# A change to a kernel

A Trainium2 kernel in raw Bass. Each change is traced through the code before it is run; then its result is given, and at the end why.

## The inputs

From the reference program:

~~~python
D_MODEL = 1024
BATCH = 1
SEQ = 256
DEPTH = 2
MIX_WIDTH = D_MODEL
LRU_WIDTH = MIX_WIDTH // 2
LRU_BLOCKS = 8
LRU_BLOCK_DIM = LRU_WIDTH // LRU_BLOCKS
CONV_WIDTH = 4
LRU_C = 8.0
N_HEADS = 8
HEAD_DIM = (MIX_WIDTH - LRU_WIDTH) // N_HEADS
N_KV = 2
Q_PER_KV = N_HEADS // N_KV
NSA_WIDTH = N_HEADS * HEAD_DIM
KV_WIDTH = N_KV * HEAD_DIM
N_BRANCHES = 3
CMP_BLOCK = 32
CMP_STRIDE = 16
SEL_BLOCK = 64
SEL_TOPN = 16
WINDOW = 512
Q_BLOCK = 128
FORCE_BONUS = 1e4
NEG = -1e30
PEER_HEADS = 8
PEER_KEYS = 128
PEER_TOPK = 16
PEER_KEY_DIM = 128
N_EXPERTS = PEER_KEYS * PEER_KEYS
PEER_CHUNK = 512
IN_SPLITS = (LRU_WIDTH, LRU_WIDTH, NSA_WIDTH, KV_WIDTH, KV_WIDTH, KV_WIDTH, KV_WIDTH, KV_WIDTH, KV_WIDTH, N_HEADS * N_BRANCHES)
IN_COLS = sum(IN_SPLITS)
ALPHA = (2 * DEPTH) ** 0.25
BETA = (8 * DEPTH) ** -0.25
LN_EPS = 1e-5
DEPTH_2 = 1
GRID_W = 64
CTX_LEN = 256
EPS = 1e-6
N_MOD = 6
MLA_V = 128
MLA_HEADS = D_MODEL // MLA_V
MLA_NOPE = 128
MLA_ROPE = 64
ROPE_BASE = 10000.0
def setup_inputs(seed=0):
    out = dict(first_inputs(seed))
    for name, value in second_inputs(seed + 1).items():
        if name != "x":
            out[name + "_2"] = value
    return out
def setup_inputs(seed=0):
    import zlib
    import numpy as np
    out = dict(_drawn_inputs(seed))
    spreads = {}
    factors = {'lru_ba': 8.0,
     'lru_bx': 7.646,
     'cmp_pos_k': 7.918,
     'cmpk_b1': 8.0,
     'cmpk_b2': 200.0,
     'cmpv_b1': 3.554,
     'gn_lru_g': 3.535,
     'gn_nsa_g': 3.478,
     'ctx_2': 3.578,
     'norm_mix_g_2': 8.0,
     'mla_q_norm_g_2': 8.0,
     'mla_kv_norm_g_2': 8.0,
     'hg_lb_logits_2': 4.856,
     'hg_norm_g_2': 6.984,
     'norm_ffn_g_2': 16.516,
     'b_router_2': 33.584,
     'b_gate_up_2': 64.0,
     'b_down_2': 200.0,
     'final_norm_g_2': 27.806}
    for name, (base, spread) in spreads.items():
        noise = np.random.default_rng([zlib.crc32(name.encode()), seed]).standard_normal(out[name].shape)
        drawn = base * np.exp(spread * noise) if base else spread * noise
        out[name] = jnp.asarray(drawn.astype(out[name].dtype))
    for name, factor in factors.items():
        out[name] = (out[name] * factor).astype(out[name].dtype)
    return out
~~~

## The kernel

This version passes the check below. Parts that the changes do not touch are left out, as marked.

~~~python
from contextlib import ExitStack
import numpy as np
import concourse.bass as bass
from concourse import mybir
F32 = mybir.dt.float32
BF16 = mybir.dt.bfloat16
F32R = mybir.dt.float32r
U32 = mybir.dt.uint32
I32 = mybir.dt.int32
ALU = mybir.AluOpType
ACT = mybir.ActivationFunctionType
AX = mybir.AxisListType
MUL, ADD, SUB, MAX, MIN, EQ = ALU.mult, ALU.add, ALU.subtract, ALU.max, ALU.min, ALU.is_equal
ALPHA = 4.0 ** 0.25
NSLOT = 3
PIECE = 4096
# ... lines 17 to 24 left out
EXTRA = 15
LEVELS = [64, 32, 16, 8, 4, 2, 1]
C_ID, C_ONE, C_IOTA, C_I16, C_PERM, C_VAL, C_E5, C_E6, C_CB, C_MF, C_MB, C_COS, C_SIN = (
    0, 128, 256, 384, 400, 528, 529, 530, 531, 771, 1027, 1283, 1539)
NC_COLS = 1795
(P_BIN, P_CW, P_CB, P_BA, P_BX, P_LAM, P_POSK, P_POSV, P_B1K, P_B2K, P_B1V, P_GL, P_GN, P_B2V, P_BTOK,
 P_W2K, P_W2V, P_SK, P_WA, P_WX) = (0, 16, 32, 36, 40, 44, 48, 80, 112, 113, 114, 115, 119, 123, 187,
                                    467, 595, 659, 915, 1427)
NP_COLS = 1939
# ... lines 34 to 46 left out
        self.sem, self.at, self.e, self.n, self.known = sem, at, None, 0, {}
    def begin(self, e):
        self.e, self.n, self.known = e, 0, {}
    def wait_ge(self, sem, n):
        if n > self.known.get(sem, 0):
            self.known[sem] = n
            if self.e is not None:
                self.e.wait_ge(sem, n)
    def settle(self, lag):
        self.wait_ge(self.sem, self.n - lag)
    def mark(self, *key):
        self.at.put(key if len(key) > 1 else key[0], self.sem, self.n)
class Tensor(Engine):
# ... lines 60 to 65 left out
    def mm(self, o, pairs):
        n = len(pairs)
        for i, (l, r) in enumerate(pairs):
            self.one(o, l, r, i == 0, i == n - 1, i == n - 1)
    def tr(self, o, src, ident):
        n = src.shape[0]
        if self.e is not None:
            self.e.transpose(o, src, ident[0:n, 0:n]).then_inc(self.sem, 1)
        self.n += 1
class Scalar(Engine):
    def act(self, o, i, f, bias=None, scale=1.0, acc=None):
        self.settle(0)
        kw = {}
        if bias is not None:
            kw["bias"] = bias
        if acc is not None:
            kw["accum_out"] = acc
        if self.e is not None:
            self.e.activation(o, i, f, scale=scale, **kw).then_inc(self.sem, 1)
        self.n += 1
class Vector(Engine):
    def tt(self, o, a, b, op, lag=0):
        self.settle(lag)
        if self.e is not None:
            self.e.tensor_tensor(o, a, b, op).then_inc(self.sem, 1)
        self.n += 1
    def ts(self, o, a, s1, s2, o1, o2, lag=0):
        self.settle(lag)
        if self.e is not None and o2 is None:
            self.e.tensor_scalar(o, a, s1, None, o1).then_inc(self.sem, 1)
        elif self.e is not None:
            self.e.tensor_scalar(o, a, s1, s2, o1, o2).then_inc(self.sem, 1)
        self.n += 1
    def stt(self, o, a, s, b, o1, o2, lag=0):
        self.settle(lag)
        if self.e is not None:
            self.e.scalar_tensor_tensor(out=o, in0=a, scalar=s, in1=b, op0=o1, op1=o2).then_inc(self.sem, 1)
        self.n += 1
# ... lines 104 to 113 left out
    def recip(self, o, i, lag=0):
        self.settle(lag)
        if self.e is not None:
            self.e.reciprocal(o, i).then_inc(self.sem, 1)
        self.n += 1
    def memset(self, o, v, lag=0):
        self.settle(lag)
        if self.e is not None:
            self.e.memset(o, v).then_inc(self.sem, 1)
        self.n += 1
    def scan(self, o, a, b, v, o1, o2, lag=0):
        self.settle(lag)
        if self.e is not None:
            self.e.tensor_tensor_scan(o, a, b, v, o1, o2).then_inc(self.sem, 1)
        self.n += 1
# ... lines 129 to 158 left out
class Sync(Engine):
    def dma(self, dst, src, sem):
        if self.e is not None:
            self.e.dma_start(dst, src).then_inc(sem, 16)
class Slots:
    def __init__(self, bufs, at):
        self.bufs, self.at, self.place = list(bufs), at, {}
        self.restart()
    def restart(self):
        self.n, self.tenant = 0, [None] * len(self.bufs)
    def take(self, *key):
        i = self.n % len(self.bufs)
        self.n += 1
        before, self.tenant[i], self.place[key] = self.tenant[i], key, i
        return self.bufs[i], self.at["back", before] if before else (None, 0)
    def of(self, *key):
        return self.bufs[self.place[key]] if key in self.place else self.bufs[0]
    def back(self, q, *key):
        self.at.put(("back", key), q.sem, q.n)
class Ring:
    def __init__(self, places, at):
        self.places, self.at, self.place = list(places), at, {}
        self.restart(len(places))
    def restart(self, first):
        self.tenant = [None] * (2 * len(self.places))
        self.in_turn(range(first))
    def in_turn(self, places):
        self.n, self.turns = 0, [2 * p + h for p in places for h in range(2)]
    def take(self, cols, *key):
        wide = cols > HALF
        if wide and self.n % 2:
            self.n += 1
        i = self.turns[self.n % len(self.turns)]
        self.n += 1 + wide
        before = [k for k in self.tenant[i:i + 1 + wide] if k]
        self.tenant[i:i + 1 + wide] = [key] * (1 + wide)
        self.place[key] = i
        return i, [self.at["back", k] for k in before]
    def half(self, i):
        return self.places[i // 2][:, i % 2 * HALF:]
    def of(self, *key):
        return self.half(self.place.get(key, 0))
# ... lines 201 to 203 left out
    def back(self, q, *key):
        self.at.put(("back", key), q.sem, q.n)
def bc(ap, axis, n):
    ap = ap.unsqueeze(axis)
    shape = list(ap.shape)
    shape[axis] = n
    return ap.broadcast_to(shape)
def build(nc, d, out):
    with ExitStack() as ctx:
# ... lines 213 to 216 left out
        at = Marks()
        P = Tensor(sem("pe_steps"), at)
        V = Vector(sem("dve_steps"), at)
        A = Scalar(sem("act_steps"), at)
        G = Vector(sem("pool_steps"), at)
        S = Sync(None, at)
        with nc.sbuf_tensor("ring", [128, NSLOT * PIECE], F32) as ring_t:
# ... lines 224 to 226 left out
        xT_t = sb("xT", 2048)
        cst = sb("cst", NC_COLS)
        pp = sb("pp", NP_COLS)
        mq = sb("mq", 64)
        mod_t = sb("mod", 96)
        sc_t = sb("sc", 256)
        mod = mod_t[:, :].rearrange("p (j v) -> p j v", v=2)
        sc = sc_t[:, :].rearrange("p (c r) -> p c r", r=32)
        ARENA = (212800 - 4 * (NSLOT * PIECE + 4096 + NC_COLS + NP_COLS + 416)) // 4 // 8 * 8
        with nc.sbuf_tensor("arena", [128, ARENA], F32) as arena:
# ... lines 237 to 241 left out
        x3 = xtok[:, :].rearrange("p (t n) -> p t n", t=2)
        xT = xT_t[:, :].rearrange("p (c t) -> p c t", c=8)
        top = [0]
        def ar(cols, dt=F32):
            a = top[0]
            top[0] += (cols + 7) // 8 * 8
            assert top[0] <= ARENA, (top[0], ARENA)
            return arena[:, a:a + cols]
        def ar3(a, b):
            return ar(a * b).rearrange("p (a b) -> p a b", a=a)
# ... lines 252 to 254 left out
        ones = cst[:, C_ONE:C_ONE + 128]
        iota = cst[:, C_IOTA:C_IOTA + 128]
        def par(c, n=1):
            return pp[:, c:c + n]
        ring = Ring([ring_t[:, i * PIECE:(i + 1) * PIECE] for i in range(NSLOT)], at)
        s_ring = [sem(f"ring{i}_landed") for i in range(2 * NSLOT)]
        fills = [0] * (2 * NSLOT)
        banks = Slots(bank, at)
        s_landed = {}
        s_out = sem("out_stored")
        def load(src, cols, *key):
            i, before = ring.take(cols, *key)
            load_at(i, before, src, cols, *key)
        def load_at(i, before, src, cols, *key):
            fills[i] += 1
            for s, n in before:
                S.wait_ge(s, n)
            S.dma(ring.half(i)[:, 0:cols], src, s_ring[i])
            at.put(("landed", key), s_ring[i], 16 * fills[i])
        def once(dst, src, *key):
            name = "_".join(str(k) for k in key)
            if name not in s_landed:
                s_landed[name] = sem(f"{name}_landed")
            S.dma(dst, src, s_landed[name])
            at.put(("landed", key), s_landed[name], 16)
# ... lines 280 to 292 left out
        def to_xT_act(tk, *key):
            for a in (0, 4):
                b = banks.of("xT", a, tk, *key)
                A.wait_ge(*at[("xT turned", a, tk, *key)])
# ... lines 297 to 307 left out
        def layer_norm_dve(form, z, ln, st, mv, dst, *key):
            for t in range(2):
# ... lines 310 to 315 left out
                V.wait_ge(*at["landed", ln])
# ... lines 317 to 324 left out
        xpad = ar3(4, 259)
        gT = ar3(4, 256)
        qT = ar3(4, 256)
        kT = ar3(4, 256)
        vtok = ar3(2, 256)
        gates = ar3(2, 24)
        alibi = ar3(8, 256)
        xc = ar3(4, 256)
        lr = ar3(4, 256)
# ... lines 334 to 388 stand in the diff
            P.wait_ge(s, n)
            P.wait_ge(*at["mod rows", j])
            P.tr(b[:, 0:128], mod_rows[j % 2], ident)
            P.mark("mod turned", j)
        def pe_mod(j):
# ... lines 394 to 397 left out
            P.wait_ge(*at["landed", ("w_mod", j)])
# ... lines 399 to 406 left out
        def dve_mod_turn(j):
            b = banks.of("modT", j)
            V.wait_ge(*at["mod turned", j])
            V.tt(mod[:, 4 * j:4 * j + 4, :], b[:, 0:128].rearrange("p (g r) -> p g r", g=4)[:, :, 0:2],
# ... lines 411 to 434 stand in the diff
            if br == 0:
                P.wait_ge(*at["kc", l])
            for g in range(2):
# ... lines 438 to 446 left out
        def pe_turns(l, i):
            tk, br = its[i]
            n_, nt = (15, 1) if br == 0 else (128, tk + 1)
            for kt in range(nt):
                for h0 in (0, 4):
                    b, (s, n) = banks.take("pT", l, i, kt, h0)
                    P.wait_ge(s, n)
                    P.wait_ge(*at["exp", l, i])
                    for h in range(h0, h0 + 4):
                        P.tr(b[0:n_, (h - h0) * 128:(h - h0) * 128 + 128],
                             sbuf[i % 2][:, h, kt * 128:kt * 128 + n_], ident)
# ... lines 458 to 464 stand in the diff
            P.wait_ge(*at["kz", l])
            w1 = ring.of("cmp_w1", l, n_)[:, 0:2048].rearrange("p (j e) -> p j e", j=32)
# ... lines 467 to 480 stand in the diff
            p_ = pbuf[i % 2]
            vo = (br - 1) * 128
# ... lines 483 to 486 left out
            if br == 0:
                P.wait_ge(*at["vc", l])
            for h in range(8):
                g = h // 4
                if br == 0:
                    pairs = [(p_[0:15, 0, h, :], vc[0:15, 64 * g:64 * g + 64])]
                else:
# ... lines 494 to 536 stand in the diff
                b, (s, n) = banks.take("tok", l, tk)
                P.wait_ge(s, n)
# ... lines 539 to 564 stand in the diff
                P.wait_ge(*at["osum", l])
# ... lines 566 to 572 stand in the diff
            lam = par(P_LAM, 4)
            V.wait_ge(*at["landed", ("pp", l)])
            V.ts(sp[:, 0:4], lam, -1.0, None, MUL, None)
            V.tt(sp[:, 4:8], lam, sp[:, 0:4], MIN)
            V.mark("lam", l)
            V.wait_ge(*at["lam exp", l])
# ... lines 579 to 586 left out
            V.tt(sp[:, 20:24], sp[:, 20:24], sp[:, 12:16], MUL)
            V.ts(sp[:, 0:4], sp[:, 0:4], 0.0, None, MAX, None)
            V.tt(sp[:, 20:24], sp[:, 20:24], sp[:, 0:4], ADD)
# ... lines 590 to 598 stand in the diff
            if i >= 2:
                V.wait_ge(*at["s read", l, i - 2])
            for g in range(2):
                for j0 in range(0, 4, per):
# ... lines 603 to 605 left out
                    V.stt(s_[:, h0:h0 + per, 0:nk], b[:, 0:per * nk].rearrange("p (h k) -> p h k", h=per), 0.125,
                          bias[:, h0:h0 + per, :], MUL, ADD)
                    banks.back(V, "s", l, i, g, j0)
            V.red(st[:, 0:8], s_[:, :, 0:nk], MAX, neg=True)
# ... lines 610 to 619 stand in the diff
            b = banks.of("o", l, i)
            o3 = osum[:, tk, :].rearrange("p (h d) -> p h d", h=8)
            V.wait_ge(*at["o", l, i])
            V.tt(o3 if br == 1 else o_tmp, b[:, :].rearrange("p (h d) -> p h d", h=8), bc(st[:, 24:32], 2, 64), MUL)
            banks.back(V, "o", l, i)
            if br != 1:
                V.tt(o3, o3, o_tmp, ADD)
        def dve_add_out(l, k, col, tk, dh):
            zz = mz[:, tk, dh * 512:dh * 512 + 512]
# ... lines 629 to 691 stand in the diff
                        s = slice(64 * g, 64 * g + 64)
# ... lines 693 to 728 stand in the diff
                for c in range(4):
# ... lines 730 to 742 stand in the diff
                A.act(s_[:, h, 0:nk], s_[:, h, 0:nk], ACT.Exp, bias=st[:, h:h + 1], acc=st[:, 8 + h:9 + h])
            A.mark("exp", l, i)
        def act_turns(l, i):
            tk, br = its[i]
            n_, nt = (15, 1) if br == 0 else (128, tk + 1)
            if i >= 2:
                A.wait_ge(*at["o", l, i - 2])
            for kt in range(nt):
                for h0 in (0, 4):
                    A.wait_ge(*at["p turned", l, i, kt, h0])
                    A.act(pbuf[i % 2][0:n_, kt, h0:h0 + 4, :],
# ... lines 754 to 813 stand in the diff
                A.act(sqb, osum[:, tk, :], ACT.Square, acc=ss[:, 4 + tk:5 + tk])
            A.act(ss[:, 6:8], ss[:, 4:6], ACT.Sqrt, scale=1.0 / 512, bias=cst[:, C_E5:C_E5 + 1])
            A.mark("nsa rms", l)
            layer_norm_act(m_mv, "mix", l)
# ... lines 818 to 825 stand in the diff
        e16 = ar(512).bitcast(BF16).rearrange("p (c n d) -> p c n d", c=2, d=2)
        keys16 = ar(64).bitcast(BF16)
# ... lines 828 to 902 left out
        def pe_stage1(l, c):
            P.wait_ge(*at["landed", ("u", l, c // 2)])
            if c >= 2:
                P.wait_ge(*at["gelu", l, c - 2])
# ... lines 907 to 917 left out
        def pe_build(l, n):
# ... lines 919 to 921 left out
            P.wait_ge(*at["gates hot", l, n])
# ... lines 923 to 940 left out
        def pe_peer(l):
            after_stage(P, "mix", l)
            route_banks.restart()
            for j in range(4):
                P.wait_ge(*at["landed", ("wq", l, j)])
# ... lines 946 to 1040 left out
        def dve_gate(l, n):
            q, t0 = n // 16, n % 16 * 16
            V.wait_ge(*at["gelu", l, 32 * q + 31])
# ... lines 1044 to 1070 left out
        def dve_add_sum(l, tk, dh):
            ds_ = slice(dh * 512, dh * 512 + 512)
            V.wait_ge(*at["summed", l, tk, dh])
            V.stt(pz[:, tk, ds_], x3[:, tk, ds_], ALPHA, acc[2 * tk + dh][:, :], MUL, ADD)
        def dve_peer(l):
# ... lines 1076 to 1084 left out
            V.wait_ge(*at["gate exp", l])
# ... lines 1086 to 1128 left out
        def act_stage1(l, c):
            A.wait_ge(*at["up", l, c])
            if c >= ROUTED:
                A.wait_ge(*at["gates split", l])
# ... lines 1133 to 1136 left out
        def act_split_u(l, c):
            if c not in turn:
                return
            A.wait_ge(*at["landed", ("u", l, c // 2)])
# ... lines 1141 to 1150 left out
        def act_split_v(l, c):
            A.wait_ge(*at["landed", ("vt", l, c // 2)])
# ... lines 1153 to 1156 left out
        def act_peer(l):
# ... lines 1158 to 1160 left out
            for j in range(4):
                for hf in range(2):
                    A.wait_ge(*at["q", l, j, hf])
# ... lines 1164 to 1180 left out
            A.wait_ge(*at["gate logits", l])
# ... lines 1182 to 1291 left out
        def pe_task(kind, k, ct):
            P.wait_ge(*at["landed", ("w_hg", kind, k)])
# ... lines 1294 to 1305 left out
        def act_task(kind, k, ct):
# ... lines 1307 to 1316 left out
            else:
                if kind == "q" and k:
                    A.wait_ge(*at["unit weighed", 1])
                if kind in ("ga", "gb") and k:
                    A.wait_ge(*at["half", 0])
# ... lines 1322 to 1324 left out
        def sp_mixer():
# ... lines 1326 to 1340 left out
            for name in "PVAG":
                S.wait_ge(*at["attended", name])
# ... lines 1343 to 1357 left out
        def pe_project(n_ct, n_, ndc, rhs, *key):
            P.wait_ge(*at[("landed", key)])
# ... lines 1360 to 1399 left out
        def pe_mixer():
            banks.restart()
            after_stage(P, "peer", 1)
            P.wait_ge(*at["landed", ("qq",)])
# ... lines 1404 to 1415 left out
            P.wait_ge(*at["landed", ("w_kvb",)])
# ... lines 1417 to 1508 left out
            P.wait_ge(*at["half", 1])
            for c in range(8):
                j, ct = c // 4, c % 4
                P.wait_ge(*at["landed", ("w_o2", j)])
# ... lines 1513 to 1535 left out
        def dve_rms(dst, *key):
            V.wait_ge(*at["rms root", *key])
# ... lines 1538 to 1561 left out
        def dve_weigh_level(u, lv):
# ... lines 1563 to 1568 left out
            V.wait_ge(*at["level exp", u, lv])
# ... lines 1570 to 1572 left out
        def dve_keep(u, lv):
            r = units[u][1]
            V.wait_ge(*at["landed", ("hmask",)])
            V.wait_ge(*at["att cleared", u])
# ... lines 1577 to 2197 left out
        def dve_further_blocks():
            cnt, nx, end, beg = [ne[:, i, :] for i in range(4)]
            kk = iota[:, 0:EXTRA]
            ek, st, off = ex[:, 0:EXTRA], ex[:, 16:16 + EXTRA], ex[:, 32:32 + EXTRA]
# ... lines 2202 to 2462 left out
        at.counting = False
        block = ctx.enter_context(nc.Block())
        @block.sync
        def _(e):
# ... lines 2467 to 2470 left out
        def _(e):
# ... lines 2472 to 2474 left out
        def _(e):
# ... lines 2476 to 2478 left out
        def _(e):
# ... lines 2480 to 2482 left out
        def _(e):
# ... lines 2484 to 2498 left out
    for tk in range(2):
# ... lines 2500 to 2526 left out
def _layout(x):
# ... lines 2528 to 2533 left out
    tok = np.concatenate([np.arange(1920, 2048), np.arange(2176, 2328)])
# ... lines 2535 to 2539 left out
    pp = np.zeros((2, 128, NP_COLS), np.float32)
# ... lines 2541 to 2614 left out
~~~

## The check

Each version is built for the chip and then run in the instruction-level simulator with its race detector on. The run must end, and the outputs must be finite and agree with the reference within bounds. A version can fail by a data race, a semaphore race, a deadlock, NaN or inf, wrong values, a read of memory that it has not written, or a refusal by the build. The simulator fills memory that was never written with NaN and refuses most reads of bytes that still belong to an earlier tile.

## Change 1, to the kernel above

~~~diff
--- before.py
+++ after.py
@@ -334,55 +334,58 @@
         ig = ar3(4, 256)
         aa = ar3(4, 256)
         th = ar3(4, 256)
+        rt = ar3(4, 256)
         sp = ar(32)
         ss = ar(16)
         mz = ar3(2, 1024)
         m_lst = ar3(4, 6)
         m_mv = ar3(2, 4)
-        gk = ar(32)
+        gk = [ar(32)[:, 0:30] for _ in range(2)]
         kcT = ar(16)
         vc = ar(128)
         kzs = [ar(32 * 30).rearrange("p (j g c) -> p j g c", j=32, g=2) for _ in range(2)]
         sbuf = [ar3(8, 256) for _ in range(2)]
         pbuf = [ar4(2, 8, 128) for _ in range(2)]
-        sts = [ar(32) for _ in range(2)]
+        sts = [ar(32) for _ in range(6)]
         mod_rows = [ar(128) for _ in range(2)]
         ylT = xpad[:, :, 0:256]
         ynT = qT
-        osum = xc.rearrange("p a b -> p (a b)").rearrange("p (t n) -> p t n", t=2)
-        o_tmp = lr[:, 0:2, :].rearrange("p a b -> p (a b)").rearrange("p (h d) -> p h d", h=8)
+        osum = ar3(2, 512)
+        o_tmp = ar3(8, 64)
         its = [(0, 1), (0, 2), (1, 1), (1, 2), (0, 0), (1, 0)]
         def in_dst(j, ct):
             return [xpad[:, ct, 3:259], gT[:, ct, :], qT[:, ct, :], kT[:, ct, :]][j]
         def mix_before(q, l):
             if l:
                 after_stage(q, "peer", l - 1)
-        def mix_first(q):
-            for k in ("cst", "x", "mq"):
-                q.wait_ge(*at["landed", (k,)])
+        def mix_first(q, l, *names):
+            if l == 0:
+                for k in names:
+                    q.wait_ge(*at["landed", (k,)])
         def sp_mixing(l):
             if l == 0:
                 once(xT, d["xT"].rearrange("(c p) t -> p c t", p=128), "xT")
-            for j in range(4):
-                load(d["w_inA"][l, j], 4096, "w_inA", l, j)
-                if j == 0:
-                    if l:
-                        S.wait_ge(*at["routed", l - 1])
-                    once(pp[:, :], d["pp"][l], "pp", l)
-                    if l == 0:
-                        once(cst[:, :], d["cst"], "cst")
-                        once(x3, d["x"].rearrange("(t p) n -> p t n", p=128), "x")
-                        once(mq[:, :], d["mq"], "mq")
+            load(d["w_inA"][l, 2], 4096, "w_inA", l, 2)
+            if l:
+                S.wait_ge(*at["routed", l - 1])
+            once(pp[:, :], d["pp"][l], "pp", l)
+            if l == 0:
+                once(mq[:, :], d["mq"], "mq")
+            load(d["w_inA"][l, 3], 4096, "w_inA", l, 3)
             load(d["w_inB"][l], 2240, "w_inB", l)
             mix_before(S, l)
             once(alibi, d["alibi"].rearrange("p (h k) -> p h k", h=8), "alibi", l)
+            if l == 0:
+                once(cst[:, :], d["cst"], "cst")
+                once(x3, d["x"].rearrange("(t p) n -> p t n", p=128), "x")
+            for j in range(2):
+                load(d["w_inA"][l, j], 4096, "w_inA", l, j)
+            for i in range(2):
+                load(d["cmp_w1"][l, i], 2048, "cmp_w1", l, i)
             for i in range(6):
                 load(d["w_mod"][6 * l + i], 4096, "w_mod", 6 * l + i)
-                if i < 2:
-                    load(d["cmp_w1"][l, i], 2048, "cmp_w1", l, i)
-                if i == 3:
-                    load(d["w_out"][l, 0], 4096, "w_out", l, 0)
-            load(d["w_out"][l, 1], 4096, "w_out", l, 1)
+            for k in range(2):
+                load(d["w_out"][l, k], 4096, "w_out", l, k)
             load(d["ln"][l, 0].partition_broadcast(128), 2048, "ln1", l)
         def pe_mod_turn(j):
             b, (s, n) = banks.take("modT", j)
@@ -411,24 +414,22 @@
                  bc(mq[:, 16 + 4 * j:20 + 4 * j], 2, 2), ADD)
             banks.back(V, "modT", j)
         def dve_mod(j):
-            if j == 0:
-                V.memset(sc, 0.0)
-                V.mark("sc cleared")
             if j % 6:
                 dve_mod_turn(j - 1)
             V.wait_ge(*at["mod", j])
             V.cp(mod_rows[j % 2], banks.of("mod", j)[:, 0:128])
             V.mark("mod rows", j)
             banks.back(V, "mod", j)
-        def act_mod(j):
-            if j == 0:
+        def act_silu(l):
+            if l == 0:
+                A.wait_ge(*at["landed", ("mq",)])
                 A.wait_ge(*at["sc cleared"])
                 A.act(sc[:, :, 0:2], mq[:, 0:16].rearrange("p (c v) -> p c v", v=2), ACT.Silu)
                 A.mark("silu c")
         def pe_scores(l, i):
             tk, br = its[i]
             nk = 15 if br == 0 else 128 * (tk + 1)
-            per = 4 if br == 0 else 2
+            per = 4 if nk <= 128 else 2
             for j in (2, 3):
                 P.wait_ge(*at["in act", l, j])
                 P.wait_ge(*at["in dve", l, j])
@@ -458,7 +459,6 @@
                     P.mark("p turned", l, i, kt, h0)
             P.mark("s read", l, i)
         def pe_compress(l, n_):
-            w2 = (P_W2K, P_W2V)[n_]
             b, (s, n) = banks.take("cmp", l, n_)
             P.wait_ge(s, n)
             P.wait_ge(*at["landed", ("cmp_w1", l, n_)])
@@ -467,14 +467,16 @@
             P.mm(b[0:64, 0:30], [(w1[:, j, :], kzs[n_][:, j, :, :]) for j in range(32)])
             P.mark("cmp", l, n_)
             ring.back(P, "cmp_w1", l, n_)
+        def pe_compressed(l, n_):
+            w2 = (P_W2K, P_W2V)[n_]
             b, (s, n) = banks.take("cmp2", l, n_)
             P.wait_ge(s, n)
             P.wait_ge(*at["cmp gelu", l, n_])
             if n_ == 0:
-                P.mm(b[:, 0:30], [(pp[0:64, w2:w2 + 128], gk[0:64, 0:30])])
+                P.mm(b[:, 0:30], [(pp[0:64, w2:w2 + 128], gk[0][0:64, :])])
             else:
                 for g in range(2):
-                    P.mm(b[0:15, 64 * g:64 * g + 64], [(gk[0:64, 15 * g:15 * g + 15], pp[0:64, w2:w2 + 64])])
+                    P.mm(b[0:15, 64 * g:64 * g + 64], [(gk[1][0:64, 15 * g:15 * g + 15], pp[0:64, w2:w2 + 64])])
             P.mark("cmp2", l, n_)
         def pe_values(l, i):
             tk, br = its[i]
@@ -494,43 +496,18 @@
                     pairs = [(p_[:, kt, h, :], vtok[:, kt, vo + 64 * g:vo + 64 * g + 64]) for kt in range(tk + 1)]
                 P.mm(b[:, h * 64:h * 64 + 64], pairs)
             P.mark("o", l, i)
-        def pe_project_out(l, k, yT, *made):
-            P.wait_ge(*at[made])
-            P.wait_ge(*at["landed", ("w_out", l, k)])
-            w = ring.of("w_out", l, k)[:, 0:PIECE].rearrange("p (c n) -> p c n", c=4)
-            for tk in range(2):
-                for dh in range(2):
-                    b, (s, n) = banks.take("out", l, k, tk, dh)
-                    P.wait_ge(s, n)
-                    P.mm(b[:, :], [(yT[:, c, tk * 128:tk * 128 + 128], w[:, c, dh * 512:dh * 512 + 512]) for c in range(4)])
-                    P.mark("out", l, k, tk, dh)
-            ring.back(P, "w_out", l, k)
-        def pe_mixing(l):
-            banks.restart()
-            mix_before(P, l)
-            if l == 0:
-                P.wait_ge(*at["landed", ("xT",)])
-                mix_first(P)
-            for j in range(4):
-                P.wait_ge(*at["landed", ("w_inA", l, j)])
-                w = ring.of("w_inA", l, j)[:, 0:PIECE].rearrange("p (c n) -> p c n", c=8)
-                for half in range(2):
-                    b, (s, n) = banks.take("in", l, j, half)
-                    P.wait_ge(s, n)
-                    for k in range(2):
-                        ct = half * 2 + k
-                        P.mm(b[:, k * 256:k * 256 + 256],
-                             [(w[:, dc, ct * 128:ct * 128 + 128], xT[:, dc, :]) for dc in range(8)])
-                    P.mark("in", l, j, half)
+        def pe_in(l, j, half):
+            P.wait_ge(*at["landed", ("w_inA", l, j)])
+            w = ring.of("w_inA", l, j)[:, 0:PIECE].rearrange("p (c n) -> p c n", c=8)
+            b, (s, n) = banks.take("in", l, j, half)
+            P.wait_ge(s, n)
+            for k in range(2):
+                ct = half * 2 + k
+                P.mm(b[:, k * 256:k * 256 + 256], [(w[:, dc, ct * 128:ct * 128 + 128], xT[:, dc, :]) for dc in range(8)])
+            P.mark("in", l, j, half)
+            if half:
                 ring.back(P, "w_inA", l, j)
-                if j == 1:
-                    P.wait_ge(*at["conv", l])
-                    for i, wcol in enumerate((P_WA, P_WX)):
-                        for ct in range(4):
-                            b, (s, n) = banks.take("gate", l, i, ct)
-                            P.wait_ge(s, n)
-                            P.mm(b[:, 0:256], [(par(wcol + 128 * ct, 128), xc[:, ct, :])])
-                            P.mark("gate", l, i, ct)
+        def pe_tok(l):
             P.wait_ge(*at["landed", ("w_inB", l)])
             w = ring.of("w_inB", l)[:, 0:2240].rearrange("p (c n) -> p c n", c=8)
             for tk in range(2):
@@ -539,26 +516,79 @@
                 P.mm(b[:, 0:280], [(xT[:, dc, tk * 128:tk * 128 + 128], w[:, dc, :]) for dc in range(8)])
                 P.mark("tok", l, tk)
             ring.back(P, "w_inB", l)
+        def pe_gates(l):
+            P.wait_ge(*at["conv", l])
+            for i, wcol in enumerate((P_WA, P_WX)):
+                for hf in range(2):
+                    b, (s, n) = banks.take("gate", l, i, hf)
+                    P.wait_ge(s, n)
+                    for k in range(2):
+                        ct = 2 * hf + k
+                        P.mm(b[:, 256 * k:256 * k + 256], [(par(wcol + 128 * ct, 128), xc[:, ct, :])])
+                    P.mark("gate", l, i, hf)
+        def pe_lru_sum(l):
+            b, (s, n) = banks.take("lru sum", l)
+            P.wait_ge(s, n)
+            P.wait_ge(*at["yl", l])
+            for tk in range(2):
+                P.mm(b[:, tk:tk + 1], [(th[:, ct, tk * 128:tk * 128 + 128], ones[:, 0:1]) for ct in range(4)])
+            P.mark("lru sum", l)
+        def pe_project_out(l, k, tk, yT, *made):
+            P.wait_ge(*at[made])
+            P.wait_ge(*at["landed", ("w_out", l, k)])
+            w = ring.of("w_out", l, k)[:, 0:PIECE].rearrange("p (c n) -> p c n", c=4)
+            for dh in range(2):
+                b, (s, n) = banks.take("out", l, k, tk, dh)
+                P.wait_ge(s, n)
+                P.mm(b[:, :], [(yT[:, c, tk * 128:tk * 128 + 128], w[:, c, dh * 512:dh * 512 + 512]) for c in range(4)])
+                P.mark("out", l, k, tk, dh)
+            if tk:
+                ring.back(P, "w_out", l, k)
+        def pe_mixing(l):
+            banks.restart()
+            mix_before(P, l)
+            mix_first(P, l, "xT")
+            for j in (2, 3):
+                for half in range(2):
+                    pe_in(l, j, half)
+            pe_tok(l)
             pe_scores(l, 0)
-            for i in range(6):
-                if i < 5:
-                    pe_scores(l, i + 1)
-                pe_turns(l, i)
-                pe_mod(6 * l + i)
-                if i < 2:
-                    pe_compress(l, i)
-                if i == 1:
-                    b, (s, n) = banks.take("lru sum", l)
-                    P.wait_ge(s, n)
-                    P.wait_ge(*at["yl", l])
-                    for tk in range(2):
-                        P.mm(b[:, tk:tk + 1], [(th[:, ct, tk * 128:tk * 128 + 128], ones[:, 0:1]) for ct in range(4)])
-                    P.mark("lru sum", l)
-                pe_values(l, i)
-                if i == 5:
-                    pe_mod_turn(6 * l + 5)
-                if i == 3:
-                    pe_project_out(l, 0, ylT, "yl", l)
+            pe_scores(l, 1)
+            for half in range(2):
+                pe_in(l, 0, half)
+            mix_first(P, l, "cst")
+            pe_turns(l, 0)
+            pe_turns(l, 1)
+            pe_scores(l, 2)
+            pe_values(l, 0)
+            pe_values(l, 1)
+            pe_gates(l)
+            pe_in(l, 1, 0)
+            pe_scores(l, 3)
+            pe_turns(l, 2)
+            pe_in(l, 1, 1)
+            pe_values(l, 2)
+            pe_turns(l, 3)
+            for n_ in range(2):
+                pe_compress(l, n_)
+            pe_values(l, 3)
+            pe_mod(6 * l)
+            for n_ in range(2):
+                pe_compressed(l, n_)
+            pe_mod(6 * l + 1)
+            pe_scores(l, 4)
+            pe_scores(l, 5)
+            pe_mod(6 * l + 2)
+            pe_turns(l, 4)
+            pe_mod(6 * l + 3)
+            pe_turns(l, 5)
+            pe_values(l, 4)
+            pe_mod(6 * l + 4)
+            pe_values(l, 5)
+            pe_mod(6 * l + 5)
+            pe_lru_sum(l)
+            pe_mod_turn(6 * l + 5)
+            pe_project_out(l, 0, 0, ylT, "yl", l)
             for tk in range(2):
                 b, (s, n) = banks.take("yT", l, tk)
                 P.wait_ge(s, n)
@@ -566,7 +596,9 @@
                 for c in range(4):
                     P.tr(b[:, c * 128:c * 128 + 128], osum[:, tk, c * 128:c * 128 + 128], ident)
                 P.mark("yT", l, tk)
-            pe_project_out(l, 1, ynT, "yn", l)
+            pe_project_out(l, 0, 1, ylT, "yl", l)
+            for tk in range(2):
+                pe_project_out(l, 1, tk, ynT, "yn", l)
             layer_norm_pe(x3, "mix", l)
             end_stage(P, "P", "mix", l)
         def dve_softplus(l):
@@ -590,9 +622,9 @@
             V.ts(sp[:, 20:24], sp[:, 20:24], -8.0, None, MUL, None)
         def dve_scores(l, i):
             tk, br = its[i]
-            s_, st = sbuf[i % 2], sts[i % 2]
+            s_, st = sbuf[i % 2], sts[i]
             nk = 15 if br == 0 else 128 * (tk + 1)
-            per = 4 if br == 0 else 2
+            per = 4 if nk <= 128 else 2
             bias = cst[:, C_CB + tk * 120:C_CB + tk * 120 + 120].rearrange("p (h c) -> p h c", h=8) \
                 if br == 0 else alibi[:, :, 256 - nk:256]
             V.wait_ge(*at["landed", ("alibi", l)])
@@ -610,10 +642,9 @@
             V.mark("max", l, i)
         def dve_values(l, i):
             tk, br = its[i]
-            st = sts[i % 2]
+            st = sts[i]
             V.wait_ge(*at["exp", l, i])
             V.recip(st[:, 16:24], st[:, 8:16])
-            V.wait_ge(*at["gates", l])
             V.tt(st[:, 24:32], st[:, 16:24], gates[:, tk, br:24:3], MUL)
             if br == 0 and tk == 0:
                 V.ts(st[:, 24:32], st[:, 24:32], cst[:, C_VAL:C_VAL + 1], None, MUL, None)
@@ -629,63 +660,16 @@
             V.wait_ge(*at["out", l, k, tk, dh])
             V.stt(zz, banks.of("out", l, k, tk, dh)[:, :], ss[:, col + tk:col + tk + 1], zz, MUL, ADD)
             banks.back(V, "out", l, k, tk, dh)
-        def dve_mixing(l):
-            mix_before(V, l)
-            V.memset(xpad[:, :, 0:3], 0.0)
-            if l == 0:
-                mix_first(V)
-            dve_softplus(l)
-            for j in range(4):
-                b = banks.of("in", l, j, 1)
-                V.wait_ge(*at["in", l, j, 1])
-                for k in range(2):
-                    V.ts(in_dst(j, 2 + k), b[:, k * 256:k * 256 + 256], par(P_BIN + 4 * j + 2 + k), None, ADD, None)
-                V.mark("in dve", l, j)
-                banks.back(V, "in", l, j, 1)
-                if j == 0:
-                    V.wait_ge(*at["in act", l, 0])
-                    for ct in range(4):
-                        for k in range(4):
-                            src = xpad[:, ct, k:k + 256]
-                            wj = par(P_CW + 4 * k + ct)
-                            if k == 0:
-                                V.ts(xc[:, ct, :], src, wj, par(P_CB + ct), MUL, ADD)
-                            else:
-                                V.stt(xc[:, ct, :], src, wj, xc[:, ct, :], MUL, ADD)
-                    V.mark("conv", l)
-                if j == 1:
-                    V.wait_ge(*at["r i", l])
-                    for ct in range(4):
-                        V.ts(lr[:, ct, :], lr[:, ct, :], sp[:, 20 + ct:21 + ct], None, MUL, None)
-                    V.tt(ig, ig, xc, MUL)
-                    V.mark("log a", l)
-                if j == 2:
-                    V.wait_ge(*at["tanh a", l])
-                    V.ts(lr, th, 1.0, None, ADD, None)
-                    V.recip(lr, lr)
-                    V.tt(lr, lr, th, MUL)
-                    V.mark("ratio", l)
-                    V.wait_ge(*at["root", l])
-                    V.tt(ig, ig, th, MUL)
-                    for ct in range(4):
-                        V.scan(xc[:, ct, :], aa[:, ct, :], ig[:, ct, :], 0.0, MUL, ADD)
-                    V.wait_ge(*at["gelu", l])
-                    V.tt(xc, xc, gT, MUL)
-                    V.tt(th, xc, xc, MUL)
-                    for ct in range(4):
-                        V.ts(ylT[:, ct, :], xc[:, ct, :], par(P_GL + ct), None, MUL, None)
-                    V.mark("yl", l)
-            for tk in range(2):
-                b = banks.of("tok", l, tk)
-                V.wait_ge(*at["tok", l, tk])
-                V.tt(vtok[:, tk, :], b[:, 0:256], par(P_BTOK, 256), ADD)
-                V.tt(gates[:, tk, :], b[:, 256:280], par(P_BTOK + 256, 24), ADD)
-                banks.back(V, "tok", l, tk)
-            V.mark("v", l)
-            dve_scores(l, 0)
+        def dve_in(l, j):
+            b = banks.of("in", l, j, 1)
+            V.wait_ge(*at["in", l, j, 1])
+            for k in range(2):
+                V.ts(in_dst(j, 2 + k), b[:, k * 256:k * 256 + 256], par(P_BIN + 4 * j + 2 + k), None, ADD, None)
+            V.mark("in dve", l, j)
+            banks.back(V, "in", l, j, 1)
+        def dve_windows(l):
+            V.wait_ge(*at["in act", l, 3])
             for n in range(2):
-                V.memset(kzs[n], 0.0)
-                V.wait_ge(*at["in act", l, 3])
                 for hf in range(2):
                     win = kT[:, n, hf * 16:hf * 16 + 240].rearrange("p (c j) -> p j c", j=16)
                     for g in range(2):
@@ -693,36 +677,115 @@
                         V.tt(kzs[n][s, hf * 16:hf * 16 + 16, g, :], win[s, :, :],
                              bc(par((P_POSK, P_POSV)[n] + hf * 16, 16), 2, 15)[s, :, :], ADD)
             V.mark("kz", l)
+        def dve_tok(l):
+            for tk in range(2):
+                b = banks.of("tok", l, tk)
+                V.wait_ge(*at["tok", l, tk])
+                V.tt(gates[:, tk, :], b[:, 256:280], par(P_BTOK + 256, 24), ADD)
+                V.tt(vtok[:, tk, :], b[:, 0:256], par(P_BTOK, 256), ADD)
+                banks.back(V, "tok", l, tk)
+            V.mark("v", l)
+        def dve_branch_gates(l):
+            V.wait_ge(*at["branch exp", l])
+            V.ts(gates, gates, 1.0, None, ADD, None)
+            V.recip(gates, gates)
+        def dve_conv(l):
+            V.wait_ge(*at["in act", l, 0])
+            for ct in range(4):
+                for k in range(4):
+                    src = xpad[:, ct, k:k + 256]
+                    wj = par(P_CW + 4 * k + ct)
+                    if k == 0:
+                        V.ts(xc[:, ct, :], src, wj, par(P_CB + ct), MUL, ADD)
+                    else:
+                        V.stt(xc[:, ct, :], src, wj, xc[:, ct, :], MUL, ADD)
+            V.mark("conv", l)
+        def dve_log_a(l):
+            V.wait_ge(*at["r i", l])
+            for ct in range(4):
+                V.ts(lr[:, ct, :], lr[:, ct, :], sp[:, 20 + ct:21 + ct], None, MUL, None)
+            V.mark("log a", l)
+            V.tt(ig, ig, xc, MUL)
+        def dve_ratio(l):
+            V.wait_ge(*at["tanh a", l])
+            V.ts(rt, th, 1.0, None, ADD, None)
+            V.recip(rt, rt)
+            V.tt(rt, rt, th, MUL)
+            V.mark("ratio", l)
+        def dve_recur(l):
+            V.wait_ge(*at["root", l])
+            V.tt(ig, ig, th, MUL)
+            for ct in range(4):
+                V.scan(xc[:, ct, :], aa[:, ct, :], ig[:, ct, :], 0.0, MUL, ADD)
+        def dve_lru_out(l):
+            V.wait_ge(*at["gelu", l])
+            V.tt(xc, xc, gT, MUL)
+            V.tt(th, xc, xc, MUL)
+            for ct in range(4):
+                V.ts(ylT[:, ct, :], xc[:, ct, :], par(P_GL + ct), None, MUL, None)
+            V.mark("yl", l)
+        def dve_compressed(l):
+            b = banks.of("cmp2", l, 0)
+            V.wait_ge(*at["cmp2", l, 0])
+            for g in range(2):
+                s = slice(64 * g, 64 * g + 64)
+                V.ts(kcT[s, 0:15], b[s, 15 * g:15 * g + 15], pp[s, P_B2K:P_B2K + 1], None, ADD, None)
+            V.mark("kc", l)
+            banks.back(V, "cmp2", l, 0)
+            b = banks.of("cmp2", l, 1)
+            V.wait_ge(*at["cmp2", l, 1])
+            V.tt(vc[0:15, :].rearrange("p (g d) -> p g d", g=2), b[0:15, 0:128].rearrange("p (g d) -> p g d", g=2),
+                 bc(pp[0:15, P_B2V:P_B2V + 64], 1, 2), ADD)
+            V.mark("vc", l)
+            banks.back(V, "cmp2", l, 1)
+        def dve_mixing(l):
+            mix_before(V, l)
+            V.memset(xpad[:, :, 0:3], 0.0)
+            for n in range(2):
+                V.memset(kzs[n], 0.0)
+            if l == 0:
+                V.memset(sc, 0.0)
+                V.mark("sc cleared")
+            dve_softplus(l)
+            dve_in(l, 2)
+            dve_windows(l)
+            dve_in(l, 3)
+            dve_tok(l)
+            mix_first(V, l, "cst", "x", "mq")
+            dve_scores(l, 0)
+            dve_scores(l, 1)
+            dve_branch_gates(l)
+            dve_in(l, 0)
+            dve_scores(l, 2)
+            dve_conv(l)
+            dve_values(l, 0)
+            dve_values(l, 1)
             V.ts(mz, x3, ALPHA, None, MUL, None)
-            for i in range(6):
-                if i < 5:
-                    dve_scores(l, i + 1)
-                dve_mod(6 * l + i)
-                if i == 0:
-                    b = banks.of("cmp2", l, 0)
-                    V.wait_ge(*at["cmp2", l, 0])
-                    for g in range(2):
-                        s = slice(64 * g, 64 * g + 64)
-                        V.ts(kcT[s, 0:15], b[s, 15 * g:15 * g + 15], pp[s, P_B2K:P_B2K + 1], None, ADD, None)
-                    V.mark("kc", l)
-                    banks.back(V, "cmp2", l, 0)
-                if i == 1:
-                    b = banks.of("cmp2", l, 1)
-                    V.wait_ge(*at["cmp2", l, 1])
-                    V.tt(vc[0:15, :].rearrange("p (g d) -> p g d", g=2), b[0:15, 0:128].rearrange("p (g d) -> p g d", g=2),
-                         bc(pp[0:15, P_B2V:P_B2V + 64], 1, 2), ADD)
-                    V.mark("vc", l)
-                    banks.back(V, "cmp2", l, 1)
-                    V.wait_ge(*at["lru rms", l])
-                    V.recip(ss[:, 2:4], ss[:, 0:2])
-                dve_values(l, i)
-                if i == 5:
-                    V.mark("osum", l)
-                    dve_mod_turn(6 * l + 5)
-                if i == 3:
-                    for tk in range(2):
-                        for dh in range(2):
-                            dve_add_out(l, 0, 2, tk, dh)
+            dve_log_a(l)
+            dve_scores(l, 3)
+            dve_in(l, 1)
+            dve_ratio(l)
+            dve_values(l, 2)
+            dve_recur(l)
+            dve_values(l, 3)
+            dve_mod(6 * l)
+            dve_compressed(l)
+            dve_mod(6 * l + 1)
+            dve_scores(l, 4)
+            dve_scores(l, 5)
+            dve_lru_out(l)
+            dve_mod(6 * l + 2)
+            dve_mod(6 * l + 3)
+            dve_values(l, 4)
+            dve_mod(6 * l + 4)
+            dve_values(l, 5)
+            V.mark("osum", l)
+            dve_mod(6 * l + 5)
+            V.wait_ge(*at["lru rms", l])
+            V.recip(ss[:, 2:4], ss[:, 0:2])
+            dve_mod_turn(6 * l + 5)
+            for dh in range(2):
+                dve_add_out(l, 0, 2, 0, dh)
             for tk in range(2):
                 b = banks.of("yT", l, tk)
                 V.wait_ge(*at["yT", l, tk])
@@ -730,13 +793,15 @@
                     V.ts(ynT[:, c, tk * 128:tk * 128 + 128], b[:, c * 128:c * 128 + 128], par(P_GN + c), None, MUL, None)
                 banks.back(V, "yT", l, tk)
             V.mark("yn", l)
+            for dh in range(2):
+                dve_add_out(l, 0, 2, 1, dh)
             V.wait_ge(*at["nsa rms", l])
             V.recip(ss[:, 8:10], ss[:, 6:8])
             layer_norm_dve(lambda tk, dh: dve_add_out(l, 1, 8, tk, dh), mz, ("ln1", l), m_lst, m_mv, x3, "mix", l)
             end_stage(V, "V", "mix", l)
         def act_exps(l, i):
             tk, br = its[i]
-            s_, st = sbuf[i % 2], sts[i % 2]
+            s_, st = sbuf[i % 2], sts[i]
             nk = 15 if br == 0 else 128 * (tk + 1)
             A.wait_ge(*at["max", l, i])
             for h in range(8):
@@ -754,60 +819,74 @@
                           banks.of("pT", l, i, kt, h0)[0:n_, :].rearrange("p (h t) -> p h t", h=4), ACT.Copy)
                     banks.back(A, "pT", l, i, kt, h0)
             A.mark("p", l, i)
+        def act_in(l, j):
+            b = banks.of("in", l, j, 0)
+            A.wait_ge(*at["in", l, j, 0])
+            for k in range(2):
+                A.act(in_dst(j, k), b[:, k * 256:k * 256 + 256], ACT.Identity, bias=par(P_BIN + 4 * j + k))
+            A.mark("in act", l, j)
+            banks.back(A, "in", l, j, 0)
+        def act_lru_gates(l):
+            for i, (bcol, dst) in enumerate(((P_BA, lr), (P_BX, ig))):
+                for hf in range(2):
+                    A.wait_ge(*at["gate", l, i, hf])
+                    for k in range(2):
+                        ct = 2 * hf + k
+                        A.act(dst[:, ct, :], banks.of("gate", l, i, hf)[:, 256 * k:256 * k + 256], ACT.Sigmoid, bias=par(bcol + ct))
+                    banks.back(A, "gate", l, i, hf)
+            A.mark("r i", l)
+        def act_decay(l):
+            A.wait_ge(*at["log a", l])
+            A.act(th, lr, ACT.Tanh, scale=-1.0)
+            A.mark("tanh a", l)
+            A.act(aa, lr, ACT.Exp)
+        def act_gelus(l):
+            A.wait_ge(*at["in dve", l, 1])
+            A.act(gT, gT, ACT.Gelu_apprx_tanh)
+            A.mark("gelu", l)
+            for i in range(2):
+                b1 = (P_B1K, P_B1V)[i]
+                A.wait_ge(*at["cmp", l, i])
+                A.act(gk[i][0:64, :], banks.of("cmp", l, i)[0:64, 0:30], ACT.Gelu_apprx_tanh, bias=pp[0:64, b1:b1 + 1])
+                A.mark("cmp gelu", l, i)
+                banks.back(A, "cmp", l, i)
         def act_mixing(l):
             mix_before(A, l)
-            if l == 0:
-                mix_first(A)
             A.wait_ge(*at["landed", ("pp", l)])
             A.wait_ge(*at["lam", l])
             A.act(sp[:, 8:12], sp[:, 4:8], ACT.Exp)
             A.mark("lam exp", l)
-            for j in range(4):
-                b = banks.of("in", l, j, 0)
-                A.wait_ge(*at["in", l, j, 0])
-                for k in range(2):
-                    A.act(in_dst(j, k), b[:, k * 256:k * 256 + 256], ACT.Identity, bias=par(P_BIN + 4 * j + k))
-                A.mark("in act", l, j)
-                banks.back(A, "in", l, j, 0)
-                if j == 1:
-                    A.wait_ge(*at["in dve", l, 1])
-                    A.act(gT, gT, ACT.Gelu_apprx_tanh)
-                    A.mark("gelu", l)
-                    for i, (bcol, dst) in enumerate(((P_BA, lr), (P_BX, ig))):
-                        for ct in range(4):
-                            A.wait_ge(*at["gate", l, i, ct])
-                            A.act(dst[:, ct, :], banks.of("gate", l, i, ct)[:, 0:256], ACT.Sigmoid, bias=par(bcol + ct))
-                            banks.back(A, "gate", l, i, ct)
-                    A.mark("r i", l)
-                    A.wait_ge(*at["log a", l])
-                    A.act(th, lr, ACT.Tanh, scale=-1.0)
-                    A.act(aa, lr, ACT.Exp)
-                    A.mark("tanh a", l)
-                if j == 2:
-                    A.wait_ge(*at["ratio", l])
-                    A.act(th, lr, ACT.Sqrt, scale=2.0)
-                    A.mark("root", l)
+            act_silu(l)
+            act_in(l, 2)
+            act_in(l, 3)
             A.wait_ge(*at["v", l])
-            A.act(gates, gates, ACT.Sigmoid)
-            A.mark("gates", l)
+            A.act(gates, gates, ACT.Exp, scale=-1.0)
+            A.mark("branch exp", l)
             act_exps(l, 0)
-            for i in range(6):
-                act_turns(l, i)
-                if i < 5:
-                    act_exps(l, i + 1)
-                act_mod(6 * l + i)
-                if i < 2:
-                    b1 = (P_B1K, P_B1V)[i]
-                    A.wait_ge(*at["cmp", l, i])
-                    A.act(gk[0:64, 0:30], banks.of("cmp", l, i)[0:64, 0:30], ACT.Gelu_apprx_tanh, bias=pp[0:64, b1:b1 + 1])
-                    A.mark("cmp gelu", l, i)
-                    banks.back(A, "cmp", l, i)
-                if i == 1:
-                    A.wait_ge(*at["lru sum", l])
-                    A.act(ss[:, 0:2], banks.of("lru sum", l)[:, 0:2], ACT.Sqrt, scale=1.0 / 512,
-                          bias=cst[:, C_E5:C_E5 + 1])
-                    A.mark("lru rms", l)
-                    banks.back(A, "lru sum", l)
+            act_exps(l, 1)
+            act_in(l, 0)
+            act_turns(l, 0)
+            act_turns(l, 1)
+            act_exps(l, 2)
+            act_lru_gates(l)
+            act_in(l, 1)
+            act_turns(l, 2)
+            act_decay(l)
+            act_exps(l, 3)
+            act_turns(l, 3)
+            act_gelus(l)
+            mix_first(A, l, "cst")
+            A.wait_ge(*at["ratio", l])
+            A.act(th, rt, ACT.Sqrt, scale=2.0)
+            A.mark("root", l)
+            act_exps(l, 4)
+            act_exps(l, 5)
+            act_turns(l, 4)
+            act_turns(l, 5)
+            A.wait_ge(*at["lru sum", l])
+            A.act(ss[:, 0:2], banks.of("lru sum", l)[:, 0:2], ACT.Sqrt, scale=1.0 / 512, bias=cst[:, C_E5:C_E5 + 1])
+            A.mark("lru rms", l)
+            banks.back(A, "lru sum", l)
             sqb = sbuf[0][:, 0:2, :].rearrange("p a b -> p (a b)")
             A.wait_ge(*at["osum", l])
             for tk in range(2):
@@ -818,8 +897,7 @@
             end_stage(A, "A", "mix", l)
         def pool_mixing(l):
             mix_before(G, l)
-            if l == 0:
-                mix_first(G)
+            mix_first(G, l, "cst", "x", "mq")
             end_stage(G, "G", "mix", l)
         top[0] = 0
         gsb = ar(768).bitcast(BF16).rearrange("p (k n d) -> p k n d", k=3, d=2)
~~~

### Trace

1. Hunks in order.
 - Allocation: new `rt`, two `gk`, six `sts`, and separate `osum` and `o_tmp`.
 - `mix_first` takes names; `sp_mixing` reorders the loads on the ring semaphores.
 - `dve_mod` and `act_mod` lose their first-trip work to `dve_mixing` and `act_silu`.
 - `per` becomes 4 when nk is 128.
 - `pe_compress` is split; gate banks are taken in pairs; `pe_project_out` goes per tk.
 - The P, V and A mixing programs are reordered. Branch gates become Exp on A plus add and reciprocal on V. `tanh a` and `log a` are marked one instruction earlier.

2. Space. ARENA is (212800 - 4*20534)/4, rounded to 32664 columns. The mixing part sums to 4112 through kT, 6720 through alibi, 12864 through `rt`, 14992 through `m_mv`, 17120 through `kzs`, 25312 through `pbuf`, 25760 through `mod_rows`, and 27296 with `osum` and `o_tmp`. That leaves over 20 KiB.

3. Ring. Wide loads take two of six halves. `w_inA` 2 and 3 and `w_inB` take n = 0, 2, 4. `w_inA` 0 and 1 take 6 and 8 (slots 0 and 1, after `back` of 2 and 3). The two `cmp_w1` loads take 10 and 11, halves 4 and 5, after `w_inB` is given back. `w_mod` 0 to 5 take slots 0,1,2,0,1,2; `w_mod` 2 waits for both `cmp_w1` backs. `w_out` 0 and 1 take slots 0 and 1, `ln1` half 4. Each refill waits for the previous tenant's reader, so increments on one `s_ring` stay ordered. The peer loads that follow start at another n; their lines are left out, though `take` derives its waits from the tenants.

4. Does any load wait on work behind it? `w_inA` 0 needs P past `pe_in(l,2,1)`, `w_inA` 1 past `pe_in(l,3,1)`, `cmp_w1` past `pe_tok`, `w_mod` 0 past `pe_in(l,0,1)`, `w_mod` 1 past `pe_in(l,1,1)`. All precede their first use on P. At l = 1 the `pp` load still follows `routed`, and `alibi` still follows `mix_before`.

5. Who waits for the constants? P needs `xT` first and waits for it; `ident` first appears in `pe_turns(l,0)`, after `mix_first(P, l, "cst")`. V waits for cst, x and mq before `dve_scores`, the first printed cst reader there. `act_silu` waits for mq and `sc cleared`; A waits for cst before `C_E5`. pp is awaited in `dve_softplus` and by A. P reads pp only after `conv` or `cmp gelu`. The middle of `dve_softplus` is left out; its printed lines use only sp and pp.

6. Start-up cycle between V and A? V marks `sc cleared`, then `lam`, then waits for `lam exp`. A waits for `lam`, makes `lam exp`, then waits for `sc cleared`. No cycle. `dve_windows` waits for `in act` 3 before `dve_in(l,3)`; A reaches it from P's half 0 of j = 3 without needing V's second half. It reads kT 0 and 1, exactly A's halves.

7. Score banks. For nk = 128, per 4 gives 4*128 = 512 fp32, one bank, and V's view `per * nk` and `back` keys agree with two takes per item. Nk = 256 keeps per 2, also 512. P's inner loop is left out.

8. Bank order, eight banks taken as the count (the list is left out). Takes 1 to 6: in2, in3, tok; 7 to 10: scores 0, 1; 11, 12: in0; 13 to 16: turns; 17 to 20: scores 2; 21, 22: o; 23 to 26: gates; 27: in1 half 0; 28 to 31: scores 3. Take 20 needs V's in0, which needs only `branch exp`. Takes 23 to 26 need turns 1 and scores 2; V does scores 2 and `conv` before any `o`. Takes 28 to 31 need in0, o0, o1 and gate 0, all already produced for their consumers.

9. Middle trip. Turns 2 take 32 to 35, needing the gate banks and in1 half 0; A does lru gates then `act_in(l,1)`. In1 half 1 takes 36, needing scores 3 on V, which follows `log a`, which follows `r i`. Turns 3 wait for `exp` 3, behind `act_decay`, which waits for `log a`. V's `ratio` waits for `tanh a` after turns 2, whose P part is already issued. `cmp gelu` needs `in dve` 1, ahead of `ratio` on V. Every wait points back.

10. Last trip. `kc` and `vc` come from `dve_compressed`, before V's scores 4. Turns 4 need `root`, from `ratio`, long done. Values 4 needs the bank of an earlier V item. `pe_lru_sum` waits for `yl`, on V ahead of mod 2. V waits for `lru rms` after `mod rows` 5, and P does the sum before the last mod turn. `pe_project_out(l,0,1)` precedes V's matching adds, and `yn` comes before those adds. No cycle appears.

11. Does marking `tanh a` before `aa` expose lr? V's next work writes `rt`, not lr, so A's Exp still reads intact lr. The scan reads `aa` after `root`; each `act` first settles A's own semaphore at lag 0, so `root` implies `aa` is done. `log a` precedes `ig * xc`, but A reads only lr, and V settles before using ig. xc is overwritten by the scan only after `root`, a chain back through `r i` to P's gate matmuls.

12. Score state. `sbuf[i % 2]` is rewritten after `s read` i-2; scores 4 and 5 come after turns 2 and 3. `pbuf` is rewritten after `o` i-2. `sts[i]` is now private, so early scores 1 and later values 0 cannot meet. `gk[0]` and `gk[1]` are separate, so both Gelus may precede both second products. `sqb` over `sbuf[0]` follows `osum`, after values 5, behind turns 4 on P; matmuls complete in program order by the Trainium skill's "TensorE: Matmul & The Clock Gate".

13. Values. 1/(1+exp(-x)) equals the removed sigmoid; V multiplies by gates only after its own reciprocal, which settles. Removing `at["gates", l]` is covered by `branch exp`. Sharing a gate bank between two finished one-matmul groups is sound: the second start clears written bits and not data, as the Trainium skill's "PSUM — Partial Sum Buffer" states. A reads only after the mark behind both, through `then_inc`.

14. Accumulating outputs: `mz` is written after x landed and before any `dve_add_out`; `ss[:, 2:4]` is made after `lru rms`. `osum` is set for each tk by br = 1 before br = 2 and br = 0 add to it: items 0 and 2 come before 1, 3, 4, 5. `xpad` becomes ylT only after `conv`, and P reads after `yl`.

15. No fault is found. The riskiest new access is the early `tanh a` beside A's read of lr, closed by `V.ts(rt, th, 1.0, None, ADD, None)` writing a separate buffer. What remains is the left-out peer loads, bank list and softplus lines. The forecast is a pass.

Verdict before the run: it passes the check (chance of passing: 84 in 100).

### Result

The version passed the check. It also gave the right result on a Trainium2 chip.

## Why change 1 passed

A near version failed with a data race:

~~~text
RaceCondition: Single-core race (core 0)
READ(arena) without proper synchronization with prior op WRITE(arena) which is Activation instruction #30, but this READ is only synchronized with Activation instructions through #25.
Prior Instruction I-31470 : ACT Activation wait:S[act_steps]>=29 out=[dt.float32@arena_set+17120:[[32664, 128], [1, 256]], dt.float32@arena_set+25320:[[32664, 128], [1, 1]]] in=[dt.float32@arena_set+17120:[[32664, 128], [1, 256]], dt.float32@arena_set+25312:[[32664, 128], [1, 1]], 1, 0] func=ActivationFunctionType.Exp  update:S[act_steps]++1
[cut]
~~~

From that version to this one:

~~~diff
--- before.py
+++ after.py
@@ -347,5 +347,5 @@
         sbuf = [ar3(8, 256) for _ in range(2)]
         pbuf = [ar4(2, 8, 128) for _ in range(2)]
-        sts = [ar(32) for _ in range(2)]
+        sts = [ar(32) for _ in range(6)]
         mod_rows = [ar(128) for _ in range(2)]
         ylT = xpad[:, :, 0:256]
@@ -623,5 +623,5 @@
         def dve_scores(l, i):
             tk, br = its[i]
-            s_, st = sbuf[i % 2], sts[i % 2]
+            s_, st = sbuf[i % 2], sts[i]
             nk = 15 if br == 0 else 128 * (tk + 1)
             per = 4 if nk <= 128 else 2
@@ -643,5 +643,5 @@
         def dve_values(l, i):
             tk, br = its[i]
-            st = sts[i % 2]
+            st = sts[i]
             V.wait_ge(*at["exp", l, i])
             V.recip(st[:, 16:24], st[:, 8:16])
@@ -802,5 +802,5 @@
         def act_exps(l, i):
             tk, br = its[i]
-            s_, st = sbuf[i % 2], sts[i % 2]
+            s_, st = sbuf[i % 2], sts[i]
             nk = 15 if br == 0 else 128 * (tk + 1)
             A.wait_ge(*at["max", l, i])
~~~

The easiest break is in the softmax statistics. V now issues `dve_scores(l, 2)` before `dve_values(l, 0)`, and A runs `act_exps(l, 2)` once `max` 2 is marked. With two buffers and `sts[i % 2]`, items 0 and 2 share one. A's `acc=st[:, 8 + h:9 + h]` for item 2 then overwrites the sums that `V.recip(st[:, 16:24], st[:, 8:16])` still needs for item 0, and `V.wait_ge(*at["exp", l, i])` covers only item 0.

The near run's message fits. The write goes to 17120 (`sbuf[0]`, 256 wide) and 25320, eight columns past `sts[0]` at 25312, so it is the first head of item 2. On A the count is `lam exp` 1, Silu 2, in 2 and in 3 up to 6, branch Exp 7, exps 0 and 1 up to 23, in 0 up to 25, turns 0 and 1 up to 29, then 30. V's "through #25" is the `in act` 0 wait in `dve_conv`. The message does not name the reader; the reciprocal of `dve_values(l, 0)` is likely.

`sts = [ar(32) for _ in range(6)]` with `sts[i]` gives every item its own sums. The rule, from the message, is that a read must be synchronized with the prior write. The version's run on the chip also gave the right result.

The trace in hindsight. Step 12 decided it, but only partly: it saw that `sts[i]` is private, yet named the wrong pair. "early scores 1 and later values 0 cannot meet" describes items that differ under `i % 2` too; the real pair is item 2's exps against values 0.

Step 8: "which needs only `branch exp`" is false, since `dve_in` also waits for `at["in", l, 0, 1]`; "need in0, o0, o1 and gate 0" is false, since takes 28 to 31 reuse takes 20 to 23, and take 20 is scores 2. Step 14: "items 0 and 2 come before 1, 3, 4, 5" is false: values 1 precedes values 2; only per tk does br = 1 come first.

Steps 3, 5, 7, 8 and 15 lean on left-out lines. The pass settles those doubts for this version.

To carry over. When a reorder puts the scores and exps of item i + 2 ahead of the values of item i, check every per-item buffer indexed `i % 2`, including small statistics that another engine reads last.
